# A change to a kernel

A Trainium2 kernel in raw Bass. Each change is traced through the code before it is run; then its result is given, and at the end why.

## The inputs

From the reference program:

~~~python
D_MODEL = 1024
BATCH = 1
SEQ = 256
DEPTH = 1
CONV_CH = D_MODEL
CONV_WIDTH = 31
N_HEADS = 16
HEAD_DIM = 64
ATTN_DIM = N_HEADS * HEAD_DIM
DILATION_GROUPS = ((128, 1), (512, 4), (2048, 16))
ATTN_BLOCK = 128
D_FF = 2816
FFN_CONV_WIDTH = 3
EPS = 1e-6
SPLITS = (2 * CONV_CH, 2 * CONV_CH + ATTN_DIM, 2 * CONV_CH + 2 * ATTN_DIM, 2 * CONV_CH + 3 * ATTN_DIM)
IN_COLS = 2 * CONV_CH + 3 * ATTN_DIM + 2 * D_MODEL
MLA_HEADS = 8
MLA_NOPE_DIM = 64
MLA_ROPE_DIM = 32
MLA_QK_DIM = MLA_NOPE_DIM + MLA_ROPE_DIM
MLA_V_DIM = 64
MLA_WIDTH = MLA_HEADS * MLA_V_DIM
MLA_Q_RANK = 384
MLA_KV_RANK = 256
ROPE_THETA = 10000.0
Q_BLOCK = 128
GLA_HEADS = 4
GLA_DV = D_MODEL // 2
GLA_DK = GLA_DV // 2
GLA_HEAD_K = GLA_DK // GLA_HEADS
GLA_HEAD_V = GLA_DV // GLA_HEADS
GLA_GATE_RANK = 16
GLA_GATE_TAU = 16.0
GLA_CHUNK = 64
D_FF_2 = -(-8 * D_MODEL // (3 * 256)) * 256
NORM_EPS = 1e-6
D_IN = sum(IN_SIZES)
_drawn_inputs = setup_inputs
def setup_inputs(seed=0):
    out = dict(first_inputs(seed))
    for name, value in second_inputs(seed + 1).items():
        if name != "x":
            out[name + "_2"] = value
    return out
def setup_inputs(seed=0):
    import zlib
    import numpy as np
    out = dict(_drawn_inputs(seed))
    spreads = {}
    factors = {'gate_b': 8.0,
     'conv_b': 2.963,
     'q_norm_g': 3.24,
     'k_norm_g': 2.852,
     'ffn_conv_b': 3.359,
     'ln_mix_2': 4.66,
     'mla_norm_cq_2': 8.0,
     'mla_norm_ckv_2': 8.0,
     'gla_b_gate_2': 5.179,
     'gla_norm_2': 8.0,
     'ln_ffn_2': 13.862,
     'final_norm_2': 8.072}
    for name, (base, spread) in spreads.items():
        noise = np.random.default_rng([zlib.crc32(name.encode()), seed]).standard_normal(out[name].shape)
        drawn = base * np.exp(spread * noise) if base else spread * noise
        out[name] = __import__('jax').numpy.asarray(drawn.astype(out[name].dtype))
    for name, factor in factors.items():
        out[name] = (out[name] * factor).astype(out[name].dtype)
    return out
~~~

## The kernel

This version passes the check below. Parts that the changes do not touch are left out, as marked.

~~~python
from contextlib import ExitStack
import numpy as np
import concourse.bass as bass
from concourse import mybir
# ... lines 5 to 10 stand in the diff
S = 256
D = 1024
KD = D // P
FT = 22
NH = 16
MH = 8
# ... lines 17 to 26 left out
TWO_PI = 2.0 * np.pi
C1 = 6.28125
C2 = float(np.float32(np.round((TWO_PI - C1) * 2 ** 19) / 2 ** 19))
C3 = float(np.float32(TWO_PI - C1 - C2))
PI_F = 3.1415925
MAGIC = 12582912.0
LEVELS = (0, 32, 16, 8, 4, 2, 1)
def rng(a, n=P):
    return list(range(a, a + n))
def stream_jobs():
    jobs = []
    def add(key, name, cols, kt):
        jobs.append((key, name, cols, kt))
# ... lines 40 to 93 left out
def place_jobs():
    at, out = 0, []
    for key, name, cols, kt in stream_jobs():
# ... lines 97 to 105 left out
def vec_at():
    at, out = 0, {}
# ... lines 108 to 115 left out
    for key, _, cols, kt, at in placed:
# ... lines 117 to 121 left out
    for key, (kt, at, w) in where.items():
# ... lines 123 to 194 left out
def two_blocks(nc, ws, x, vecs, pos, w_gate2, tabs, masks, out):
    V, NV = vec_at()
    _, n_chunks = place_jobs()
    WHERE, ENDS, USED, BLOCKS = milestones()
# ... lines 199 to 202 left out
    def last_chunk(key):
        kt, at, w = WHERE[key]
# ... lines 205 to 207 left out
    with ExitStack() as st:
        def sem(name):
            return st.enter_context(nc.semaphore(name))
        def sb(c, name, shape, dt=F32):
            return c.enter_context(nc.sbuf_tensor(name, shape, dt))
# ... lines 213 to 258 left out
        with ExitStack() as c:
# ... lines 260 to 266 left out
            gq = sb(c, "gq", [P, 2, S])
            gk = sb(c, "gk", [P, 2, S])
            og = sb(c, "og", [P, 4, S])
            glr = sb(c, "glr", [P, S])
            bc = sb(c, "bc", [P, 2, S])
            eb = sb(c, "eb", [P, 2, 2 * S])
            qL = sb(c, "qL", [P, 2, S])
            kL = sb(c, "kL", [P, 2, S])
            att = sb(c, "att", [P, 4, 512])
            kd = sb(c, "kd", [P, 2, S])
# ... lines 277 to 283 stand in the diff
                QH = sb(h, "QH", [P, MH, S])
            with ExitStack() as h:
                mh3 = sb(h, "mh3", [P, 3, 2, S], F32R)
        at, tmp = att[:, 0:2, :], att[:, 2:4, :]
        cm = tmp[:, 0, :]
        sS2 = cc[:, :, :].rearrange("p a s -> p (a s)")[:, 0:1152].rearrange("p (a s) -> p a s", a=3)
        sT2 = eb[:, :, :].rearrange("p a s -> p (a s)")[:, 0:768].rearrange("p (a s) -> p a s", a=2)
        sP2 = att[:, :, :].rearrange("p a s -> p (a s)")[:, 0:1152].rearrange("p (a s) -> p a s", a=3)
        gx, ge = eb[:, 0, :], eb[:, 1, :]
        bcf = bc[:, :, :].rearrange("p a s -> p (a s)")
        gqf = gq[:, :, :].rearrange("p a s -> p (a s)")
        gkf = gk[:, :, :].rearrange("p a s -> p (a s)")
        QL = [qL[:, :, :], go[:, 0:2, :]]
        KL = [kL[:, :, :], go[:, 2:4, :]]
        QLf = [q_.rearrange("p a s -> p (a s)") for q_ in QL]
        KLf = [k_.rearrange("p a s -> p (a s)") for k_ in KL]
        bv64 = bcf.rearrange("p (n w) -> p n w", w=64)
# ... lines 301 to 308 left out
        s_x = [sem("s_x0"), sem("s_x1")]
        s_vc, s_wg2, s_caus, s_msk, s_pos, s_out = (sem(n) for n in (
            "s_vc", "s_wg2", "s_caus", "s_msk", "s_pos", "s_out"))
        s_raw = [sem(f"s_raw{i}") for i in range(NRAW)]
        s_tb = [sem(f"s_tb{i}") for i in range(3)]
        s_hi, s_lov, s_log, s_mm = sem("s_hi"), sem("s_lov"), sem("s_log"), sem("s_mm")
        s_bank = [sem(f"s_bank{i}") for i in range(8)]
        s_con, s_cst, s_zero = sem("s_con"), sem("s_cst"), sem("s_zero")
        s_sq, s_add, s_sum, s_rms, s_nt, s_nhi, s_nlv, s_nlg = (sem(n) for n in (
            "s_sq", "s_add", "s_sum", "s_rms", "s_nt", "s_nhi", "s_nlv", "s_nlg"))
        s_xgh, s_xgl = sem("s_xgh"), sem("s_xgl")
        s_tapv, s_prod, s_tapg = sem("s_tapv"), sem("s_prod"), sem("s_tapg")
        s_hsq, s_hsum, s_hr, s_hsc = sem("s_hsq"), sem("s_hsum"), sem("s_hr"), sem("s_hsc")
        s_sc, s_max, s_exp, s_rec, s_nrm, s_tr, s_pv, s_ohi = (
            [sem(f"{n}{a}") for a in range(2)] for n in ("s_sc", "s_max", "s_exp", "s_rec", "s_nrm", "s_tr", "s_pv", "s_ohi"))
        s_ca, s_ctanh, s_cg, s_chi, s_clo = (sem(n) for n in ("s_ca", "s_ctanh", "s_cg", "s_chi", "s_clo"))
        s_mix, s_mixh, s_mixl = ([sem(f"{n}{a}") for a in range(2)] for n in ("s_mix", "s_mixh", "s_mixl"))
        s_t1, s_t2, s_row = sem("s_t1"), sem("s_t2"), sem("s_row")
        s_tanh, s_mul, s_gat, s_fhi, s_flg, s_flv = (
            [sem(f"{n}{a}") for a in range(2)] for n in ("s_tanh", "s_mul", "s_gat", "s_fhi", "s_flg", "s_flv"))
# ... lines 329 to 336 stand in the diff
        FROM = norm_counts()
        def on_gpsimd(c):
            return c < 64 and c % 4 == 3
        LOW = {}
        for c in range(n_chunks):
            n = c // 4 if c < 64 else 16
            LOW[c] = (s_log, c // 4 + 1) if on_gpsimd(c) else (s_lov, c + 1 - n)
        ACC = {i: px[3][:, S * (n % 2):S * (n % 2) + S] for n, i in enumerate(CONV_V)}
# ... lines 345 to 355 left out
        BANK, px_of = {}, {}
# ... lines 357 to 375 left out
        def _(e):
            uses, turn, seen = [0] * 8, {}, [-1]
            JOBS, SMALL, VALUES, LINEAR = (0, 1, 2, 3), (4, 5, 6), (7,), (4, 5, 6, 7)
            FEW = (0, 1, 2)
            def take(key, ring):
                n = turn[ring] = turn.get(ring, -1) + 1
                b = ring[n % len(ring)]
                if uses[b]:
                    e.wait_ge(s_bank[b], uses[b])
                uses[b] += 1
                BANK[key] = (s_bank[b], uses[b])
                px_of[key] = px[b]
                return px[b]
            def job(key, xs, ready=None, rings=None):
# ... lines 390 to 392 left out
                for k in range(kt):
# ... lines 394 to 401 left out
                    first, end = k == 0, k == kt - 1
# ... lines 403 to 415 left out
            def sums(inst, ring=SMALL):
# ... lines 417 to 425 left out
                e.matmul(b[:, 0:S], ones[:, :], sq[:, sq_slot(inst, n - 1), :], start=False, stop=True,
                         skip_group_check=True).then_inc(s_sum, 1)
# ... lines 428 to 452 left out
            def values_full(a, h, vt, sT_):
                j, par = h % 2, h % 2
# ... lines 455 to 460 left out
                e.matmul(b[:, P:S], v1, sT_[:, j, S:384], start=False, stop=(par == 1),
                         skip_group_check=True).then_inc(s_pv[a], 1)
# ... lines 463 to 543 left out
            job(("gq", 0), HX)
            b = take("dl", SMALL)
            e.wait_ge(s_glr, 1)
            e.wait_ge(s_wg2, 16)
            e.matmul(b[:, 0:S], wg2[64:80, 0:P], glr[64:80, :], start=True, stop=True, skip_group_check=True)
            e.matmul(b[:, S:2 * S], wg2[64:80, P:2 * P], glr[64:80, :], start=False, stop=True,
                     skip_group_check=True).then_inc(s_dl, 1)
            b = take("rk", SMALL)
            e.wait_ge(*BANK[("kr", 0), 0])
            e.matmul(b[:, 0:S], vc[0:64, V["sel"]:V["sel"] + P], glr[0:64, :], start=True, stop=True).then_inc(s_rk, 1)
            for key in (("gq", 1), ("gk", 0), ("gk", 1), ("gv", 0)):
# ... lines 555 to 576 stand in the diff
                e.wait_ge(s_dk, 1)
                for t in range(2):
                    for p_ in range(2):
                        m = e.transpose(b[:, t * S + p_ * P:t * S + p_ * P + P], KL[1][:, p_, t * P:t * P + P], ident[:, :])
                m.then_inc(s_tk, 1)
            def chunk_sums():
                bs = [take(("cu", ci), LINEAR) for ci in range(3)]
# ... lines 584 to 586 left out
                for ci in range(3):
                    o, t = 64 * (ci % 2), ci // 2
                    for p_ in range(2):
                        m = e.matmul(bs[ci][:, p_ * S:p_ * S + S], kd[o:o + 64, t, p_ * P:p_ * P + P],
                                     gv[o:o + 64, t, p_ * S:p_ * S + S], start=(p_ == 0), stop=True, skip_group_check=True)
                    m.then_inc(s_cu, 1)
            def linear_out():
# ... lines 594 to 600 stand in the diff
                        h = 2 * p_ + par
                        for t in range(2):
                            e.matmul(b[:, p_ * S + t * P:p_ * S + t * P + P], gv[:, t, h * P:h * P + P],
                                     at[:, par, (2 * p_ + t) * P:(2 * p_ + t) * P + P],
                                     start=(p_ == 0 and t == 0), stop=False, skip_group_check=True)
                    for p_ in range(2):
                        for ci in range(1, 4):
                            m = e.matmul(b[:, p_ * S + ci * 64:p_ * S + ci * 64 + 64], gs[o:o + 64, ci - 1, p_, :],
                                         qL[o:o + 64, p_, ci * 64:ci * 64 + 64], start=False, stop=True,
                                         skip_group_check=True)
                    m.then_inc(s_go, 1)
            def linear_sums():
                for pr in range(2):
                    b = take(("gs", pr), LINEAR)
                    e.wait_ge(s_gsq, 2 * pr + 2)
                    for n in range(2):
                        m = e.matmul(b[:, n * S:n * S + S], ones[:, :], sq[:, 2 * pr + n, :], start=(n == 0), stop=True,
                                     skip_group_check=True)
                    m.then_inc(s_gsm, 1)
            def linear(key):
# ... lines 621 to 623 left out
                elif n == 7:
                    turn_keys()
                elif n == 8:
                    chunk_sums()
                elif n == 10:
# ... lines 629 to 653 left out
            for n in range(MH + 5):
                if n < MH:
                    e.wait_ge(*BANK[("qh", n), 0])
                    e.wait_ge(*BANK[("kn", n // 2), 0])
                    if n == 0:
                        e.wait_ge(*BANK["rk"])
                        e.wait_ge(s_pad, 3)
# ... lines 661 to 682 left out
        def _(e):
# ... lines 684 to 695 left out
            def square(inst, i, tile):
                n, half, _ = NORMS[inst]
                to = sqa[:, half, :] if i == 0 else sq[:, sq_slot(inst, i), :]
                if i > NSQ:
                    e.wait_ge(s_add, FROM["add"][inst] + i - NSQ)
                e.activation(to, tile, ACT.Square).then_inc(s_sq, 1)
            def rms(inst, n):
                R = rst[:, NORMS[inst][2], 0:S]
                e.wait_ge(s_sum, FROM["sum"][inst] + 1)
                e.activation(R, px_of["sum", inst][:, 0:S], ACT.Ln, bias=vec("eps"), scale=1.0 / n).then_inc(
                    BANK["sum", inst][0], 1)
                e.wait_ge(*BANK["sum", inst])
                e.activation(R, R, ACT.Exp, scale=-0.5).then_inc(s_rms, 1)
            def high_tiles(inst, n, to, behind=None):
                for i in range(n):
# ... lines 711 to 713 left out
                    e.activation(to[:, i, 0, :], sq[:, nt_slot(inst, i), :], ACT.Copy).then_inc(s_nhi, 1)
            def copy_out(key, dst, scale=1.0):
                beside(key)
                e.wait_ge(s_mm, ENDS[key])
                e.activation(dst, px_of[key, 0][:, 0:S], ACT.Copy, scale=scale).then_inc(BANK[key, 0][0], 1)
            def copy_rows(key, dst):
                e.wait_ge(s_mm, ENDS[key])
                for t in range(2):
                    e.activation(dst[t], px_of[key, t][:, :], ACT.Copy).then_inc(BANK[key, t][0], 1)
# ... lines 723 to 734 left out
            def products(c):
                for i, j in TAPS_G.get(c, ()):
                    a, w = CI[:, i, j:j + S], cw5[:, j * 8 + i:j * 8 + i + 1]
                    if j == 0:
# ... lines 739 to 741 left out
                        e.activation(CA[:, i, :], a, ACT.Identity, scale=w, bias=vec("conv_b", i)).then_inc(s_prod, 1)
                    else:
# ... lines 744 to 747 left out
                        e.activation(ct[:, j % 4, :], a, ACT.Copy, scale=w).then_inc(s_prod, 1)
# ... lines 749 to 755 left out
            for i in range(KD):
# ... lines 757 to 761 left out
                e.activation(sg[:, i % 3, :], px_of[("ag", i), 0][:, 0:S], ACT.Tanh, scale=0.5).then_inc(
# ... lines 763 to 778 left out
            def gate(n):
# ... lines 780 to 782 left out
                e.activation(G[:, n % 8, :], px_of[("g", n), 0][:, 0:S], ACT.Tanh, scale=0.5, bias=hb[:, n:n + 1]).then_inc(
                    BANK[("g", n), 0][0], 1)
            def qkg(m):
# ... lines 786 to 789 left out
                if 0 <= m - 2 < 16:
# ... lines 791 to 794 left out
                    e.activation(R, px_of["hs", h][:, 0:S], ACT.Ln, bias=vec("eps"), scale=1.0 / 64).then_inc(
                        BANK["hs", h][0], 1)
                    e.wait_ge(*BANK["hs", h])
                    e.activation(R, R, ACT.Exp, scale=-0.5).then_inc(s_hr, 1)
# ... lines 799 to 801 left out
                if w in "qk":
# ... lines 803 to 805 left out
                    e.activation(QR[i % 4] if w == "q" else K[:, i, :], px_of[(w, i), 0][:, 0:S], ACT.Copy).then_inc(
# ... lines 807 to 819 left out
            def probs_out(a, h, sT_):
# ... lines 821 to 823 left out
                e.activation(sT_[:, h % 2, :], px_of["tr", a, h][:, 0:384], ACT.Copy).then_inc(BANK["tr", a, h][0], 1)
            def values_high(a, h, to):
                if h % 2:
                    e.wait_ge(s_pv[a], h + 1)
                    e.activation(to[:, h // 2, 0, :], px_of["pv", a, h // 2][:, 0:S], ACT.Copy).then_inc(s_ohi[a], 1)
# ... lines 829 to 839 left out
            def conv_high(i):
                e.wait_ge(s_cg, i + 1)
                e.wait_ge(s_mm, ENDS["g", 15])
                e.activation(hx[:, i, 0, :], CA[:, i, :], ACT.Copy, scale=vec("conv_norm_g", i)).then_inc(s_chi, 1)
            for i in range(KD):
# ... lines 845 to 858 left out
                for n in SILUS.get(i, ()):
# ... lines 860 to 863 left out
                    e.activation(sg[:, n % 3, :], CA[:, n, :], ACT.Tanh, scale=cg5[:, n:n + 1]).then_inc(s_ctanh, 1)
            def split_high(a, i, G, to, after):
                e.wait_ge(s_mix[a], i + 1)
                e.wait_ge(s_mm, after)
                e.activation(to, G[:, i, :], ACT.Copy).then_inc(s_mixh[a], 1)
# ... lines 869 to 871 left out
            def residual(key, i, inst, g, free):
# ... lines 873 to 876 left out
                if g:
                    e.wait_ge(s_mm, free)
                    e.activation(hx[:, i, 0, :], X[:, i, :], ACT.Copy, scale=vec(g, i)).then_inc(s_xgh, 1)
# ... lines 880 to 888 left out
            def ffn(f):
                kg, ku, kdn, inst, g, before, after, g_after = FFNS[f]
                keys = [(k, i) for i in range(FT) for k in (kg, ku)]
                def row(n):
# ... lines 893 to 907 left out
                    elif n >= 4:
                        e.wait_ge(s_mm, ENDS[keys[n]])
                        e.activation(buf, px_of[keys[n], 0][:, 0:S], ACT.Copy).then_inc(BANK[keys[n], 0][0], 1)
                def tanh(i):
# ... lines 912 to 914 left out
                    e.activation(tt[:, i % NB, :], ug[:, i % NB, :], ACT.Tanh, scale=0.5).then_inc(s_tanh[f], 1)
# ... lines 916 to 926 left out
                for n in range(4, 2 * FT):
                    beside(keys[n])
                    if n % 2 == 0:
                        if n == 4:
                            tanh(0)
                        elif n == 6:
# ... lines 933 to 940 left out
                for i in range(KD):
                    residual((kdn, i), i, after, g_after, ENDS[keys[-1]])
                    if f == 0 and i == 0:
                        rotary()
                    elif f == 0 and i == 4:
                        sines()
            ffn(0)
            e.wait_ge(s_mm, ENDS["dn", 7])
# ... lines 949 to 955 stand in the diff
                    rms("mix", D)
            high_tiles("mix", KD, hx, ("ckv", 0))
            for n in range(3):
                e.wait_ge(*BANK[("cq", n), 0])
                if n == 1:
                    e.wait_ge(s_nlv, FROM["nlv"]["cq"])
                elif n == 2:
# ... lines 963 to 971 left out
            e.activation(glr[64:80, :], px_of[("kr", 0), 0][64:80, 0:S], ACT.Copy).then_inc(s_glr, 1)
            rms("cq", 3 * P)
            high_tiles("cq", 3, cx[:, 0:3, :, :])
            copy_out(("gq", 0), gq[:, 0, :], 0.125)
            e.wait_ge(*BANK["dl"])
            e.activation(ge, gx, ACT.Abs).then_inc(s_da, 1)
            e.wait_ge(s_rk, 1)
            turned = px_of["rk"][:, 0:S].rearrange("p (a s) -> p a s", a=1)
            e.activation(KH[64:P, :, 0, :], turned[64:P].to_broadcast([64, 4, S]), ACT.Copy)
            e.activation(KH[0:64, :, 1, :], turned[0:64].to_broadcast([64, 4, S]), ACT.Copy).then_inc(BANK["rk"][0], 1)
            copy_out(("gq", 1), gq[:, 1, :], 0.125)
# ... lines 983 to 986 left out
            e.activation(ge, ge, ACT.Exp, scale=-1.0).then_inc(s_da, 1)
            e.wait_ge(s_da, 2)
            e.activation(ge, ge, ACT.Ln, bias=vec("one")).then_inc(s_da, 1)
            copy_out(("gk", 0), gk[:, 0, :])
            copy_out(("gk", 1), gk[:, 1, :])
            for c in range(first_chunk(("gv", 0)), last_chunk(("gv", 0)) + 1):
                highs(ahead(c) + 1)
            copy_rows(("gv", 0), [gv[:, t, :] for t in range(2)])
# ... lines 995 to 1007 stand in the diff
                             scale=1.0 / 16).then_inc(s_dec, 1)
            def linear(key):
                n = GLA_AFTER.get(key)
                if n is None:
                    return
                if n < 6:
                    factors(n + 1)
                elif n == 6:
                    decays()
                elif n == 7:
                    e.wait_ge(s_tk, 1)
                    e.activation(kd[:, :, :].rearrange("p a s -> p (a s)"), px_of["tk"][:, :], ACT.Copy).then_inc(
                        BANK["tk"][0], 1)
                elif n == 10:
                    for par in range(2):
                        e.wait_ge(s_go, par + 1)
                        e.activation(go[:, par, :], px_of["lo", par][:, 0:S], ACT.Copy)
                        e.activation(go[:, 2 + par, :], px_of["lo", par][:, S:2 * S], ACT.Copy).then_inc(
                            BANK["lo", par][0], 1)
                elif n == 11:
# ... lines 1028 to 1030 left out
                elif n == 12:
                    e.preload_act_table_set(LOG)
                    for pr in range(2):
                        R = rst[:, pr, :]
                        e.wait_ge(s_gsm, pr + 1)
                        e.activation(R, px_of["gs", pr][:, :], ACT.Ln, bias=vec("eps"), scale=1.0 / P).then_inc(
                            BANK["gs", pr][0], 1)
                        e.wait_ge(*BANK["gs", pr])
                        e.activation(R, R, ACT.Exp, scale=-0.5).then_inc(s_gr, 1)
# ... lines 1040 to 1048 left out
            for i in range(4):
# ... lines 1050 to 1052 left out
                e.activation(KH[64:P, i, 1, :], px_of[("kn", i), 0][64:P, 0:S], ACT.Copy).then_inc(BANK[("kn", i), 0][0], 1)
# ... lines 1054 to 1060 left out
            for i in range(4):
                beside(("og", i))
                e.wait_ge(s_mm, ENDS["og", i])
                e.activation(og[:, i, :], px_of[("og", i), 0][:, 0:S], ACT.Tanh, scale=0.5).then_inc(s_ogt, 1)
                linear(("og", i))
            def late(key):
                beside(key)
                if key[0] == "g2":
# ... lines 1069 to 1071 left out
                    e.activation(G[:, n % 8, :], px_of[key, 0][:, 0:S], ACT.Tanh, scale=0.5).then_inc(BANK[key, 0][0], 1)
# ... lines 1073 to 1075 left out
            for n in range(MH + 5):
# ... lines 1077 to 1083 left out
                if n == 4:
                    e.wait_ge(s_dk, 2)
# ... lines 1086 to 1094 left out
            for n, i in enumerate((2, 5)):
                e.wait_ge(s_og, n + 1)
                e.activation(X[:, i, :], X[:, i, :], ACT.Copy, scale=vec("final_norm_2", i)).then_inc(s_oa, 1)
        @block.vector
        def _(e):
            made = [0]
            def lows(c):
                while made[0] <= c:
# ... lines 1103 to 1109 left out
                    e.tensor_tensor(wlo[:, n % NSL, :], raw[:, n % NRAW, :], whi[:, n % NSL, :], ALU.subtract).then_inc(
# ... lines 1111 to 1123 left out
            def low_tile(inst, i, to):
                if i % 2 == 0:
                    e.wait_ge(s_nhi, FROM["nhi"][inst] + i + 1)
                    e.tensor_tensor(to[:, i, 1, :], sq[:, nt_slot(inst, i), :], to[:, i, 0, :], ALU.subtract).then_inc(
# ... lines 1128 to 1209 left out
            def values_low(a, i, to):
                e.wait_ge(s_ohi[a], i + 1)
                e.tensor_tensor(to[:, i, 1, :], px_of["pv", a, i][:, 0:S], to[:, i, 0, :], ALU.subtract).then_inc(
# ... lines 1213 to 1228 left out
            def conv_low(i):
                e.wait_ge(s_chi, i + 1)
                e.scalar_tensor_tensor(out=hx[:, i, 1, :], in0=CA[:, i, :], scalar=vec("conv_norm_g", i),
                                       in1=hx[:, i, 0, :], op0=ALU.mult, op1=ALU.subtract).then_inc(s_clo, 1)
# ... lines 1233 to 1273 left out
            def low_gained(i, inst, g, free):
                e.wait_ge(s_xgh, FROM["xgh"][inst] + i + 1)
                e.wait_ge(s_mm, free)
                e.scalar_tensor_tensor(out=hx[:, i, 1, :], in0=X[:, i, :], scalar=vec(g, i), in1=hx[:, i, 0, :],
                                       op0=ALU.mult, op1=ALU.subtract).then_inc(s_xgl, 1)
            for i in range(KD):
                residual(("wo", i), i, "n2", "norm2_g", ENDS["co", 7])
            def rotary(n):
# ... lines 1282 to 1287 left out
                elif n == 1:
                    e.tensor_scalar(ang, r0, vec("inv"), None, ALU.mult).then_inc(s_rot, 1)
                elif n == 2:
                    e.tensor_scalar(kf, ang, 1.0 / TWO_PI, MAGIC, ALU.mult, ALU.add).then_inc(s_rot, 1)
                elif n == 3:
                    e.tensor_scalar(kf, kf, MAGIC, None, ALU.subtract).then_inc(s_rot, 1)
# ... lines 1294 to 1296 left out
                elif n == 7:
                    e.tensor_scalar(kf, ang, vec("over"), -TWO_PI, ALU.is_gt, ALU.mult).then_inc(s_rot, 1)
                elif n == 8:
                    e.scalar_tensor_tensor(out=r1, in0=kf, scalar=vec("shift"), in1=ang, op0=ALU.add,
                                           op1=ALU.add).then_inc(s_rot, 1)
                elif n == 9:
                    e.tensor_scalar(r1, r1, PI_F, -PI_F, ALU.min, ALU.max).then_inc(s_rot, 1)
                else:
                    e.wait_ge(s_sin, 1)
                    e.tensor_scalar(rope[:, 0, :], rope[:, 0, :], vec("sgn"), None, ALU.mult).then_inc(s_rot, 1)
# ... lines 1307 to 1310 left out
            def ffn(f):
# ... lines 1312 to 1341 left out
                def low(i):
                    e.wait_ge(s_fhi[f], i + 1)
                    e.tensor_tensor(fx[:, i, 1, :], tt[:, i % NB, :], fx[:, i, 0, :], ALU.subtract).then_inc(s_flv[f], 1)
# ... lines 1345 to 1376 left out
            def latent(n, key):
                e.wait_ge(s_mm, ENDS[key])
                e.tensor_tensor(cc[:, n, :], px_of[key, 0][:, 0:S], rst[:, 0, 0:S], ALU.mult).then_inc(BANK[key, 0][0], 1)
# ... lines 1380 to 1401 left out
            b = px_of[("kr", 0), 0]
            e.tensor_tensor(glr[0:64, :], b[0:64, 0:S], rope[0:64, 0, :], ALU.mult).then_inc(BANK[("kr", 0), 0][0], 1)
            norm("cq", cc[:, 0:3, :], "mla_norm_cq_2", cx[:, 0:3, :, :])
            beside(("gq", 0))
            e.wait_ge(s_dl, 1)
            for i in range(2):
                m = e.tensor_scalar(gx[:, i * S:i * S + S], px_of["dl"][:, i * S:i * S + S], vec("gla_b_gate_2", i), None,
                                    ALU.add)
            m.then_inc(BANK["dl"][0], 1)
            beside(("gq", 1))
            norm("ckv", cc[:, 3:5, :], "mla_norm_ckv_2", cx[:, 3:5, :, :])
            beside(("gk", 0))
            e.wait_ge(s_da, 3)
            e.scalar_tensor_tensor(out=gx, in0=gx, scalar=0.0, in1=ge, op0=ALU.min, op1=ALU.subtract).then_inc(s_ds, 1)
            e.wait_ge(s_ds, 1)
            e.wait_ge(s_con, 9)
# ... lines 1418 to 1453 stand in the diff
                    return
# ... lines 1455 to 1467 stand in the diff
                    e.tensor_tensor(KLf[1], gkf, eb[:, 1, :], ALU.mult).then_inc(s_dk, 1)
                    e.wait_ge(s_dec, 2)
                    e.wait_ge(s_pr, 7)
                    e.tensor_tensor(qL[:, :, :].rearrange("p a s -> p (a s)"), gqf, eb[:, 0, :], ALU.mult).then_inc(s_dk, 1)
                elif n == 9:
                    e.wait_ge(s_dec, 3)
                    for ci in range(3):
                        e.wait_ge(s_cu, ci + 1)
                        if ci:
                            e.wait_ge(*BANK["cu", ci - 1])
                        for p_ in range(2):
                            for hf in range(2):
                                r = slice(64 * hf, 64 * hf + 64)
                                U = px_of["cu", ci][r, p_ * S + hf * P:p_ * S + hf * P + P]
                                if ci == 0:
                                    m = e.tensor_copy(gs[r, 0, p_, :], U)
                                else:
                                    m = e.scalar_tensor_tensor(
                                        out=gs[r, ci, p_, :], in0=gs[r, ci - 1, p_, :], scalar=ebl[r, p_, ci:ci + 1], in1=U,
                                        op0=ALU.mult, op1=ALU.add)
                        m.then_inc(BANK["cu", ci][0], 1)
                elif n in (13, 14):
                    pr = n - 13
                    e.wait_ge(s_gr, pr + 1)
                    for k in range(2):
                        h = 2 * pr + k
                        e.scalar_tensor_tensor(out=go[:, h, :], in0=go[:, h, :], scalar=vec("gla_norm_2"),
                                               in1=rst[:, pr, k * S:k * S + S], op0=ALU.mult, op1=ALU.mult).then_inc(s_gn, 1)
                elif n == 15:
                    for h in (0, 2):
# ... lines 1498 to 1504 stand in the diff
                if h == 0:
                    e.wait_ge(s_pad, 2)
                e.tensor_tensor(QH[:, h, :], px_of[("qh", h), 0][:, 0:S], rope[:, 1 + h % 2, :], ALU.mult).then_inc(
                    BANK[("qh", h), 0][0], 1)
                linear(("qh", h))
            for i in range(4):
# ... lines 1511 to 1514 left out
            for i in range(4):
                beside(("og", i))
                e.wait_ge(s_ogt, i + 1)
                e.scalar_tensor_tensor(out=og[:, i, :], in0=og[:, i, :], scalar=1.0, in1=px_of[("og", i), 0][:, 0:S],
                                       op0=ALU.add, op1=ALU.mult).then_inc(BANK[("og", i), 0][0], 1)
                linear(("og", i))
            def late(key):
# ... lines 1522 to 1524 left out
                else:
# ... lines 1526 to 1528 left out
                    e.scalar_tensor_tensor(out=GB2[:, i, :], in0=GB2[:, i, :], scalar=1.0, in1=px_of[key, 0][:, 0:S],
# ... lines 1530 to 1556 left out
        def _(e):
            made = [0]
            def lows(c):
                while made[0] <= c:
# ... lines 1561 to 1567 left out
                    e.tensor_tensor(wlo[:, n % NSL, :], raw[:, n % NRAW, :], whi[:, n % NSL, :], ALU.subtract).then_inc(
# ... lines 1569 to 1572 left out
            def low_tiles(inst, to, behind=None):
                for i in range(1, NORMS[inst][0], 2):
# ... lines 1575 to 1577 left out
                    e.tensor_tensor(to[:, i, 1, :], sq[:, nt_slot(inst, i), :], to[:, i, 0, :], ALU.subtract).then_inc(
# ... lines 1579 to 1649 left out
            def split_low(a, i, G, to, hi, after):
                e.wait_ge(s_mixh[a], i + 1)
                e.tensor_tensor(to, G[:, i, :], hi, ALU.subtract).then_inc(s_mixl[a], 1)
# ... lines 1653 to 1656 left out
            def plain_rows():
                e.wait_ge(s_mul[0], FT)
                e.memset(rope[0:64, 1, :], 96.0 ** -0.5).then_inc(s_pad, 1)
                e.memset(rope[64:P, 2, :], 96.0 ** -0.5).then_inc(s_pad, 1)
                e.wait_ge(s_pad, 2)
            def ffn(f):
# ... lines 1663 to 1668 left out
                def low(i):
                    e.wait_ge(s_fhi[f], i + 1)
                    e.tensor_tensor(fx[:, i, 1, :], tt[:, i % NB, :], fx[:, i, 0, :], ALU.subtract).then_inc(s_flg[f], 1)
# ... lines 1672 to 1678 left out
                product(FT - 1)
                if f == 0:
                    plain_rows()
                for i in range(KD):
                    add_square(after, i)
            ffn(0)
# ... lines 1685 to 1690 stand in the diff
            low_tiles("mix", hx, ("ckv", 0))
# ... lines 1692 to 1719 stand in the diff
                e.tensor_tensor(go[:, h, :], go[:, h, :], og[:, h, :], ALU.mult).then_inc(s_gg, 1)
            for h in (1, 3):
                e.wait_ge(s_gph, h + 1)
                e.tensor_tensor(cx[:, h, 1, :], go[:, h, :], cx[:, h, 0, :], ALU.subtract).then_inc(s_gpg, 1)
            for i in range(KD):
                split_low(1, i, GA2, MX[i][1], MX[i][0], ENDS["go", 7])
# ... lines 1726 to 1732 left out
        def _(e):
# ... lines 1734 to 1742 left out
            def table(h):
                if h >= 3:
                    e.wait_ge(*BANK["sc", 0, h - 3])
                e.dma_start(tb[:, h % 3, :], tabs[h]).then_inc(s_tb[h % 3], 16)
# ... lines 1747 to 1765 left out
def shape_constants():
    p = np.arange(P)[:, None]
    d = P + p - np.arange(S)[None, :]
    count = ((d >= 0) & (d <= 128)).astype(np.float64) + ((d >= 0) & (d % 4 == 0)) + ((d >= 0) & (d % 16 == 0))
    lc = np.where(count > 0, np.log(np.maximum(count, 1)), NEG)
    tabs = np.empty((NH + 1, P, S), np.float32)
    for h in range(NH):
        slope = 2.0 ** (-8.0 * (h + 1) / NH)
# ... lines 1774 to 1792 stand in the diff
    a = {k: np.ascontiguousarray(v) for k, v in inputs.items()}
    placed, n_chunks = place_jobs()
    ws = np.zeros((n_chunks, P, CW), np.float32)
    for _, name, cols, kt, at in placed:
        w = a[name][0]
        n = len(cols)
        for k in range(kt):
            b = at + k * (n // P)
            o = b % CB * P
            ws[b // CB, :, o:o + n] = w[k * P:(k + 1) * P][:, cols]
    tabs, ms, inv, sgn, over, shift = shape_constants()
    V, NV = vec_at()
    vecs = np.zeros((P, NV), np.float32)
    def put(name, rows):
        vecs[:, V[name]:V[name] + rows.shape[0]] = rows.T
    for name in ("norm1_g", "gate_b", "conv_b", "conv_norm_g", "norm2_g", "ffn_conv_b", "ln_mix_2", "mla_norm_cq_2",
                 "mla_norm_ckv_2", "gla_b_gate_2", "gla_norm_2", "ln_ffn_2", "final_norm_2", "conv_w", "ffn_conv_w"):
        put(name, a[name].reshape(-1, P))
    put("qg", np.concatenate([a["q_norm_g"][0]] * 2)[None])
    put("kg", np.concatenate([a["k_norm_g"][0]] * 2)[None])
    put("inv", inv[None])
    put("sgn", sgn[None])
    put("over", over[None])
    put("shift", shift[None])
    put("eps", np.full((1, P), EPS, np.float32))
    put("one", np.ones((1, P), np.float32))
    put("sel", np.tile(np.eye(32, dtype=np.float32), (4, 4)))
    xs = np.ascontiguousarray(a["x"][0].T.reshape(KD, P, S).transpose(1, 0, 2).reshape(P, KD * S))
# ... lines 1821 to 1832 left out
~~~

## The check

Each version is built for the chip and then run in the instruction-level simulator with its race detector on. The run must end, and the outputs must be finite and agree with the reference within bounds. A version can fail by a data race, a semaphore race, a deadlock, NaN or inf, wrong values, a read of memory that it has not written, or a refusal by the build. The simulator fills memory that was never written with NaN and refuses most reads of bytes that still belong to an earlier tile. The race detector takes semaphore waits and drains, with what follows from them, as order. Queue order serves between TensorE's matmuls and transposes, except in the row-tile case below; on another engine it does not order a compute instruction's write after an earlier compute instruction's read, whatever the distance. It also counts as data races, when nothing orders them, two engines on one PSUM bank and 32-partition quadrant, reads included; two matmuls from different row tiles of one tiling mode into one bank and quadrant; and two Pool instructions in which different Q7 cores both read or both write the same 16 partitions, the cores being counted from each operand's start partition. A wait on an engine's compute instruction covers its earlier compute instructions. Most reads of SBUF or PSUM bytes last written under another tensor's name are refused, padding included.

## Change 1, to the kernel above

~~~diff
--- before.py
+++ after.py
@@ -5,6 +5,7 @@
 F32 = mybir.dt.float32
 F32R = mybir.dt.float32r
 I32 = mybir.dt.int32
+U32 = mybir.dt.uint32
 ALU = mybir.AluOpType
 ACT = mybir.ActivationFunctionType
 P = 128
@@ -277,7 +278,7 @@
             gs = sb(c, "gs", [P, 3, 2, P])
             ebl = sb(c, "ebl", [P, 2, 4])
             go = sb(c, "go", [P, 4, S])
-            msk = sb(c, "msk", [P, 7, P])
+            msk = sb(c, "msk", [P, P + 6 * 64])
             mx2 = sb(c, "mx2", [P, MH, 8])
             ax2 = sb(c, "ax2", [P, 4, 2, S], F32R)
             with ExitStack() as h:
@@ -329,8 +330,8 @@
         s_rot, s_sin, s_glr, s_rk, s_dl, s_da, s_ds = (sem(n) for n in (
             "s_rot", "s_sin", "s_glr", "s_rk", "s_dl", "s_da", "s_ds"))
         s_pad = sem("s_pad")
-        s_fs, s_fa, s_fe, s_kl, s_ql, s_pr, s_la, s_dec, s_dk, s_tk, s_cu, s_go = (sem(n) for n in (
-            "s_fs", "s_fa", "s_fe", "s_kl", "s_ql", "s_pr", "s_la", "s_dec", "s_dk", "s_tk", "s_cu", "s_go"))
+        s_fs, s_fe, s_ql, s_pr, s_dec, s_dk, s_tk, s_cu, s_go = (sem(n) for n in (
+            "s_fs", "s_fe", "s_ql", "s_pr", "s_dec", "s_dk", "s_tk", "s_cu", "s_go"))
         s_gsq, s_gsm, s_gr, s_ogt, s_gn, s_gg, s_gph, s_gpv, s_gpg = (sem(n) for n in (
             "s_gsq", "s_gsm", "s_gr", "s_ogt", "s_gn", "s_gg", "s_gph", "s_gpv", "s_gpg"))
         s_ov, s_og, s_oa = sem("s_ov"), sem("s_og"), sem("s_oa")
@@ -555,22 +556,24 @@
                 job(key, HX)
             def products(n):
                 if n == 0:
-                    q_, k_ = gq, gk
-                else:
-                    q_, k_ = QL[n % 2], KL[n % 2]
-                bs = [take(("pr", n, par), LINEAR) for par in range(2)]
-                if n == 0:
+                    bs = [take(("pr", 0, par), LINEAR) for par in range(2)]
                     for key in (("gq", 0), ("gq", 1), ("gk", 0), ("gk", 1)):
                         e.wait_ge(*BANK[key, 0])
                 else:
+                    b = take(("pr", n), LINEAR)
                     e.wait_ge(s_ql, n)
-                    e.wait_ge(s_kl, n)
                 for par in range(2):
                     o = 64 * par
                     for i in range(4):
                         p_, t = i // 2, i % 2
-                        m = e.matmul(bs[par][:, i * P:i * P + P], k_[o:o + 64, p_, t * P:t * P + P],
-                                     q_[o:o + 64, p_, t * P:t * P + P], start=(i == 0), stop=True, skip_group_check=True)
+                        if n == 0:
+                            m = e.matmul(bs[par][:, i * P:i * P + P], gk[o:o + 64, p_, t * P:t * P + P],
+                                         gq[o:o + 64, p_, t * P:t * P + P], start=(i == 0), stop=True,
+                                         skip_group_check=True)
+                        else:
+                            m = e.matmul(b[:, (4 * par + i) * 64:(4 * par + i) * 64 + 64],
+                                         KL[n % 2][o:o + 64, p_, t * P:t * P + P], QLf[n % 2][o:o + 64, i * 64:i * 64 + 64],
+                                         start=(i + par == 0), stop=True, skip_group_check=True)
                 m.then_inc(s_pr, 1)
             def turn_keys():
                 b = take("tk", LINEAR)
@@ -594,7 +597,7 @@
                 bs = [take(("lo", par), LINEAR) for par in range(2)]
                 e.wait_ge(*BANK["cu", 2])
                 e.wait_ge(s_dk, 2)
-                e.wait_ge(s_la, 12)
+                e.wait_ge(*BANK["pr", 6])
                 for par in range(2):
                     b, o = bs[par], 64 * par
                     for p_ in range(2):
@@ -949,7 +952,7 @@
             e.wait_ge(s_sin, 1)
             e.dma_start(wg2[64:80, :], w_gate2).then_inc(s_wg2, 16)
             e.dma_start(caus[:, :], tabs[NH]).then_inc(s_caus, 16)
-            e.dma_start(msk[:, :, :], masks.rearrange("p (l i) -> p l i", l=7)).then_inc(s_msk, 16)
+            e.dma_start(msk[:, :], masks).then_inc(s_msk, 16)
             for n, key in enumerate((("cq", 0), ("cq", 1), ("cq", 2), ("ckv", 0))):
                 beside(key)
                 if n == 0:
@@ -995,13 +998,10 @@
             def factors(n):
                 E = eb[:, n % 2, :]
                 e.wait_ge(s_fs, n)
-                e.activation(E, E, ACT.Abs).then_inc(s_fa, 1)
-                e.wait_ge(s_fa, n)
-                e.activation(E, E, ACT.Exp, scale=-1.0 / 16).then_inc(s_fe, 1)
+                e.activation(E, E, ACT.Exp, scale=1.0 / 16).then_inc(s_fe, 1)
             def decays():
                 e.wait_ge(s_fs, 7)
                 e.activation(eb[:, 1, :], eb[:, 1, :], ACT.Exp, scale=-1.0 / 16).then_inc(s_dec, 1)
-                e.wait_ge(s_kl, 6)
                 e.wait_ge(s_ql, 6)
                 e.activation(eb[:, 0, :], bcf, ACT.Exp, scale=1.0 / 16).then_inc(s_dec, 1)
                 e.activation(ebl[:, :, :].rearrange("p a c -> p (a c)"), last64.rearrange("p n w -> p (n w)"), ACT.Exp,
@@ -1418,36 +1418,49 @@
             e.tensor_tensor_scan(bcf, cm, gx, 0.0, ALU.mult, ALU.add).then_inc(s_ds, 1)
             beside(("gk", 1))
             beside(("gv", 0))
+            def halves(t, n):
+                v = t.rearrange("p (n w) -> p n w", w=2 * LEVELS[n])
+                return v[:, :, 0:LEVELS[n]], v[:, :, LEVELS[n]:2 * LEVELS[n]]
             def factors(n):
                 s = LEVELS[n]
-                bv = bcf.rearrange("p (n w) -> p n w", w=2 * s)
+                first, second = halves(bcf, n)
+                to_first, to_second = halves(eb[:, n % 2, :], n)
+                border = first[:, :, s - 1:s].to_broadcast([P, 512 // (2 * s), s])
                 if n == 1:
                     e.wait_ge(s_ds, 2)
-                if n > 2:
-                    e.wait_ge(s_kl, n - 2)
-                e.tensor_tensor(eb[:, n % 2, :].rearrange("p (n w) -> p n w", w=2 * s), bv,
-                                bv[:, :, s - 1:s].to_broadcast([P, 512 // (2 * s), 2 * s]), ALU.subtract).then_inc(s_fs, 1)
-            def scaled_queries(n):
+                e.tensor_tensor(to_first, border, first, ALU.subtract)
+                e.tensor_tensor(to_second, second, border, ALU.subtract).then_inc(s_fs, 1)
+            def scaled_halves(n):
                 e.wait_ge(s_fe, n)
                 if n == 1:
-                    e.wait_ge(*BANK[("gq", 1), 0])
+                    for key in (("gq", 0), ("gq", 1), ("gk", 0), ("gk", 1)):
+                        e.wait_ge(*BANK[key, 0])
+                    e.wait_ge(s_pad, 5)
                 if n >= 2:
                     e.wait_ge(s_pr, n - 1)
-                e.tensor_tensor(QLf[n % 2], gqf, eb[:, n % 2, :], ALU.mult).then_inc(s_ql, 1)
+                s = LEVELS[n]
+                first, second = halves(eb[:, n % 2, :], n)
+                e.tensor_tensor(halves(KLf[n % 2], n)[0], halves(gkf, n)[0], first, ALU.mult)
+                e.tensor_tensor(QLf[n % 2][:, 0:S].rearrange("p (n w) -> p n w", w=s), halves(gqf, n)[1], second,
+                                ALU.mult).then_inc(s_ql, 1)
             def level_add(n):
-                mb = msk[:, n:n + 1, :].to_broadcast([P, 4, P])
                 e.wait_ge(s_pr, n + 1)
                 if n == 0:
                     e.wait_ge(s_msk, 16)
-                for par in range(2):
-                    bt = px_of["pr", n, par][:, :].rearrange("p (a i) -> p a i", a=4)
-                    to = at if n == 0 else tmp
-                    if n == 1:
-                        e.wait_ge(s_ds, 2)
-                    elif n > 1:
-                        e.wait_ge(s_la, 2 * (n - 2) + par + 1)
-                    e.tensor_tensor(to[:, par, :].rearrange("p (a i) -> p a i", a=4), bt, mb, ALU.mult).then_inc(
-                        BANK["pr", n, par][0], 1)
+                    mb = msk[:, 0:P].rearrange("p (a i) -> p a i", a=1).to_broadcast([P, 4, P])
+                    for par in range(2):
+                        e.tensor_tensor(at[:, par, :].rearrange("p (a i) -> p a i", a=4),
+                                        px_of["pr", 0, par][:, :].rearrange("p (a i) -> p a i", a=4), mb,
+                                        ALU.mult).then_inc(BANK["pr", 0, par][0], 1)
+                else:
+                    s = LEVELS[n]
+                    for par in range(2):
+                        e.wait_ge(*BANK["pr", 0, par])
+                    mb = msk[:, P + 64 * (n - 1):P + 64 * n].bitcast(U32).rearrange("p (a n w) -> p a n w", a=1, w=s)
+                    to = at.rearrange("p q (a n w) -> p (q a) n w", a=4, w=2 * s)[:, :, :, s:2 * s]
+                    e.copy_predicated(to, mb.to_broadcast([P, 8, 64 // s, s]),
+                                      px_of["pr", n][:, :].rearrange("p (a n w) -> p a n w", a=8, w=s)).then_inc(
+                                          BANK["pr", n][0], 1)
             def linear(key):
                 n = GLA_AFTER.get(key)
                 if n is None:
@@ -1455,13 +1468,12 @@
                 if n < 6:
                     factors(n + 1)
                 elif n == 6:
-                    e.wait_ge(s_kl, 5)
                     e.tensor_tensor(eb[:, 1, :].rearrange("p (n w) -> p n w", w=64), bv64,
                                     last64.to_broadcast([P, 8, 64]), ALU.subtract).then_inc(s_fs, 1)
                 if n < 8:
                     level_add(n - 1)
                 if n < 6:
-                    scaled_queries(n + 1)
+                    scaled_halves(n + 1)
                 elif n == 6:
                     e.wait_ge(s_dec, 1)
                     e.wait_ge(s_pr, 6)
@@ -1498,7 +1510,7 @@
                         e.wait_ge(s_gph, h + 1)
                         e.tensor_tensor(cx[:, h, 1, :], go[:, h, :], cx[:, h, 0, :], ALU.subtract).then_inc(s_gpv, 1)
             factors(1)
-            scaled_queries(1)
+            scaled_halves(1)
             for h in range(MH):
                 beside(("qh", h))
                 e.wait_ge(s_mm, ENDS["qh", h])
@@ -1685,6 +1697,8 @@
             e.wait_ge(s_mm, ENDS["dn", 7])
             e.wait_ge(s_sin, 1)
             e.memset(mv[:, :, :, 1, :], 0.0).then_inc(s_pad, 1)
+            for n in range(2):
+                e.memset(KLf[n], 0.0).then_inc(s_pad, 1)
             e.memset(cm, 1.0).then_inc(s_con, 1)
             e.wait_ge(s_con, 8)
             e.memset(cm.rearrange("p (a b) -> p a b", b=64)[:, :, 0:1], 0.0).then_inc(s_con, 1)
@@ -1692,28 +1706,6 @@
             add_square("cq", 1)
             low_tiles("cq", cx[:, 0:3, :, :])
             low_tiles("ckv", cx[:, 3:5, :, :])
-            def scaled_keys(n):
-                e.wait_ge(s_fe, n)
-                if n == 1:
-                    e.wait_ge(*BANK[("gk", 1), 0])
-                    e.wait_ge(*BANK[("gk", 0), 0])
-                if n >= 2:
-                    e.wait_ge(s_pr, n - 1)
-                e.tensor_tensor(KLf[n % 2], gkf, eb[:, n % 2, :], ALU.mult).then_inc(s_kl, 1)
-            def level_sum(n):
-                for par in range(2):
-                    e.wait_ge(*BANK["pr", n, par])
-                    if n == 1:
-                        e.wait_ge(*BANK["pr", 0, par])
-                    else:
-                        e.wait_ge(s_la, 2 * (n - 2) + par + 1)
-                    e.tensor_tensor(at[:, par, :], at[:, par, :], tmp[:, par, :], ALU.add).then_inc(s_la, 1)
-            scaled_keys(1)
-            for n in range(1, 8):
-                if n < 6:
-                    scaled_keys(n + 1)
-                if n > 1:
-                    level_sum(n - 1)
             for h in range(4):
                 e.wait_ge(s_gn, h + 1)
                 e.wait_ge(*BANK[("og", h), 0])
@@ -1774,19 +1766,18 @@
         tabs[h] = np.where(count > 0, lc - slope * d, NEG)
     tabs[NH] = np.where(d >= 0, 0.0, NEG)
     j, i = np.arange(P)[:, None], np.arange(P)[None, :]
-    ms = np.zeros((P, 7, P), np.float32)
-    for n, s in enumerate(LEVELS):
-        if s == 0:
-            ms[:, n] = j == i
-        else:
-            ms[:, n] = (j // (2 * s) == i // (2 * s)) & (j % (2 * s) < s) & (i % (2 * s) >= s)
+    ms = [(j == i).astype(np.float32)]
+    for s in LEVELS[1:]:
+        m = (j // (2 * s) == i // (2 * s)) & (j % (2 * s) < s)
+        ms.append(m[:, i[0] % (2 * s) >= s].astype(np.float32))
+    ms = np.concatenate(ms, 1)
     half = np.arange(16, dtype=np.float32) / np.float32(16)
     inv = (np.float32(1.0) / (np.float32(10000.0) ** half)).astype(np.float32)
     q = np.arange(P)
     cosine = q % 64 < 32
     sgn = np.where(~cosine & (q % 32 < 16), -1.0, 1.0).astype(np.float32)
     over, shift = (np.where(cosine, np.pi / 2, v).astype(np.float32) for v in (100.0, 0.0))
-    return tabs, ms.reshape(P, 7 * P), inv[q % 16], sgn, over, shift
+    return tabs, ms, inv[q % 16], sgn, over, shift
 def kernel(**inputs):
     import concourse.bacc as bacc
     from concourse.bass_utils import run_bass_kernel_spmd
~~~

### Trace

1. Hunks in order.
 - `U32` is added.
 - `msk` goes from [P,7,P] to [P,512]; 128 + 6*64 = 512.
 - Semaphores `s_fa`, `s_kl`, `s_la` go.
 - TensorE `products(n)`: level 0 keeps two banks. Levels 1 to 6 take one bank `("pr", n)` and write eight blocks of 64 columns.
 - `linear_out` waits on `BANK["pr", 6]` in place of `s_la` 12.
 - The mask DMA copies `masks` whole.
 - ScalarE `factors` drops Abs; `decays` drops the wait `s_kl` 6.
 - VectorE: `factors` writes two halves of `eb`, `scaled_halves` writes half of KL and a compact QL, and `level_add` uses `copy_predicated` into `at`.
 - GpSimd: two memsets of `KLf` are added, and `scaled_keys`/`level_sum` are removed.
 - The host packs the masks.

2. `msk`. The host builds 128 diagonal columns, then 64 columns for each of six levels, 512 in all. SBUF use falls by 384*4 = 1536 bytes per partition. The DRAM declaration of `masks` is in lines left out; nothing rests on it here.

3. `products`, level 0. `bs` has two banks. par 0 reads partitions 0:64 into `bs[0]`, and par 1 reads 64:128 into `bs[1]`. The two row groups never share a bank, so this level closes.

4. `products`, level 1. One `b = take(("pr", n), LINEAR)`.
 - par=0, i=0: stationary `KL[1][0:64, 0, 0:128]`, moving `QLf[1][0:64, 0:64]`, output `b[:, 0:64]`, start=True. K=64 at row 0, M=128, so all four quadrants are written.
 - par=0, i=3: output `b[:, 192:256]`.
 - par=1, i=0: stationary `KL[1][64:128, 0, 0:128]`, output `b[:, 256:320]`. K=64 at row 64, M=128, the same four quadrants.
 - par=1, i=3: output `b[:, 448:512]`.
 The eight outputs make 512 fp32 words, exactly one 2 KiB bank.

5. Is anything between par=0, i=3 and par=1, i=0? The loop has no `wait_ge`; the only increment is `m.then_inc(s_pr, 1)` after the last matmul. The two matmuls have the same 64x128 tile shape and sit in different row tiles (0 and 64). Does queue order serve? It does between TensorE's matmuls and transposes, except across row tiles of one tiling mode that write one bank and quadrant. The Trainium skill's PSUM page says that different row tiles may not access one bank at the same time, and reports a collision error when they write one bank and quadrant. Disjoint columns do not help, since the conflict is per bank and quadrant. Levels 3 and 6 run the same loop with the same pair. The old `bs[par]` kept the row tiles apart, and that separation is gone. This is a data race on every schedule.

6. Do `has_written` bits spoil the values? Only the first matmul has start=True. It clears the bits of the whole bank over all quadrants; later blocks overwrite their own columns. The values would be right without the collision.

7. `linear_out` and `chunk_sums` still use `bs[par]` and `bs[ci]`, so K=64 matmuls of different row tiles fall in different banks there.

8. Could it deadlock before that? `scaled_halves(1)` waits `s_pad` 5. `plain_rows` gives 2, the `mv` memset 1, the two KL memsets 2: five. GpSimd issues these before its norm tiles and none of them waits on the linear stage. PE `products(1)` waits `s_ql` 1, which `scaled_halves(1)` gives before the `qh` loop. `level_add(n)` waits `s_pr` n+1. `BANK["pr", 6]` is met by `level_add(6)` at step n=7, before the tenth. No cycle appears in the printed lines.

9. `eb` reuse. `factors(n+1)` overwrites the slot that `scaled_halves(n-1)` read on VectorE. `scaled_halves(n)` waited `s_fe` n, which follows `s_fs` n, whose instruction was issued after `scaled_halves(n-1)`; a wait covers earlier instructions of that engine. For n=6, the write of `eb[:,1]` follows `scaled_halves(6)`, which waited `s_fe` 6. Ordered. `decays` rewrites `eb[:,0]` after `s_ql` 6, which covers both products of level 6.

10. Values. `border - first` and `second - border` replace minus the absolute difference. `bc` sums nonpositive terms, `min(gx,0) - ln(1+..)`, so both differences are negated magnitudes except where `cm` resets the scan. It resets at multiples of 64, and the largest pair spans 64, so no reset falls inside one. The scale 1/16 is therefore right.

11. Unwritten keys. Level 1 writes only first halves of KL, and the second halves are zeros from the memset. Later levels leave finite stale keys there, and the mask `j % (2*s) < s` discards their rows. QL columns 0:256 are all written. KL[1] and `qL` are rewritten whole later, at n=6, after `s_pr` 6 and 7.

12. `copy_predicated`: output `at` is fp32 in SBUF, the data is in PSUM as the only PSUM tensor input, and the mask is a uint32 view in SBUF, with 1.0 bits nonzero. Shapes are [P,8,64//s,s] on all three. Level 0 finishes first through `BANK["pr", 0, par]`. Each level writes disjoint cells of `at`. For PE, `linear_out` waits `BANK["pr", 6]`, whose increment covers the earlier copies on VectorE.

13. Weighing. The fault is in `products(1)`: K=64 matmuls from row tiles 0 and 64 write one bank and all its quadrants with no wait between them. It is certain, first met at level 1, and no earlier failure shows. The forecast is a data race by PSUM bank conflict between row tiles.

Verdict before the run: it fails with a data race (chance of passing: 4 in 100).

### Result

The version failed with a data race.

~~~text
PsumBankConflict: PSUM bank conflict (core 0): PE WRITE(px6) and the earlier PE WRITE(px6) both use PSUM bank 6, partitions 0-31, and nothing orders them: the earlier instruction is PE instruction #3878 and engine PE is only synchronized with PE instructions through #3839. PSUM collision: two Tensor Engine matmuls from different row tiles (stationary operands at SBUF partitions 0 and 64, tiling mode 64x128) write the same PSUM bank quadrant (partitions 0-127 and 0-127) without ordering. The PE array runs different row tiles of one tiling mode concurrently; on trn2 this is NRT error 1004 (PSUM_COLLISION) at 4 or more fp32 columns per matmul and silently wrong sums at 1-2 columns.
Prior Instruction I-4518 :  PE Matmult out=[dt.float32@px6_set+192:[[512, 128], [1, 64]]] in=[dt.float32@go_set+192:[[1024, 64], [1, 64]], dt.float32@go_set+896:[[1024, 64], [1, 128]]] start_tensor_calc=False stop_tensor_calc=True tile_size=(64, 128) tile_position=(0, 0) 
Current Instruction I-4519 :  PE Matmult out=[dt.float32@px6_set+256:[[512, 128], [1, 64]]] in=[dt.float32@go_set+65536:[[1024, 64], [1, 64]], dt.float32@go_set+66048:[[1024, 64], [1, 128]]] start_tensor_calc=False stop_tensor_calc=True tile_size=(64, 128) tile_position=(64, 0) 
  Fil
~~~

## Trying a fix

Step 5 found this fault. PE #3878 is par 0, i=3 (tile position (0, 0), px6+192) and the current I-4519 is par 1, i=0 (position (64, 0), px6+256), with PE synchronized only through #3839. The repair gives each row tile its own bank from level 1 on, as level 0 has; `level_add` and `linear_out` follow the new keys.

~~~diff
--- before.py
+++ after.py
@@ -556,10 +556,9 @@
                 job(key, HX)
             def products(n):
+                bs = [take(("pr", n, par), LINEAR) for par in range(2)]
                 if n == 0:
-                    bs = [take(("pr", 0, par), LINEAR) for par in range(2)]
                     for key in (("gq", 0), ("gq", 1), ("gk", 0), ("gk", 1)):
                         e.wait_ge(*BANK[key, 0])
                 else:
-                    b = take(("pr", n), LINEAR)
                     e.wait_ge(s_ql, n)
                 for par in range(2):
@@ -572,7 +571,7 @@
                                          skip_group_check=True)
                         else:
-                            m = e.matmul(b[:, (4 * par + i) * 64:(4 * par + i) * 64 + 64],
+                            m = e.matmul(bs[par][:, i * 64:i * 64 + 64],
                                          KL[n % 2][o:o + 64, p_, t * P:t * P + P], QLf[n % 2][o:o + 64, i * 64:i * 64 + 64],
-                                         start=(i + par == 0), stop=True, skip_group_check=True)
+                                         start=(i == 0), stop=True, skip_group_check=True)
                 m.then_inc(s_pr, 1)
             def turn_keys():
@@ -598,5 +597,5 @@
                 e.wait_ge(*BANK["cu", 2])
                 e.wait_ge(s_dk, 2)
-                e.wait_ge(*BANK["pr", 6])
+                e.wait_ge(*BANK["pr", 6, 1])
                 for par in range(2):
                     b, o = bs[par], 64 * par
@@ -1455,11 +1454,11 @@
                 else:
                     s = LEVELS[n]
+                    mb = msk[:, P + 64 * (n - 1):P + 64 * n].bitcast(U32).rearrange("p (a n w) -> p a n w", a=1, w=s)
                     for par in range(2):
-                        e.wait_ge(*BANK["pr", 0, par])
-                    mb = msk[:, P + 64 * (n - 1):P + 64 * n].bitcast(U32).rearrange("p (a n w) -> p a n w", a=1, w=s)
-                    to = at.rearrange("p q (a n w) -> p (q a) n w", a=4, w=2 * s)[:, :, :, s:2 * s]
-                    e.copy_predicated(to, mb.to_broadcast([P, 8, 64 // s, s]),
-                                      px_of["pr", n][:, :].rearrange("p (a n w) -> p a n w", a=8, w=s)).then_inc(
-                                          BANK["pr", n][0], 1)
+                        e.wait_ge(*BANK["pr", n - 1, par])
+                        to = at[:, par, :].rearrange("p (a n w) -> p a n w", a=4, w=2 * s)[:, :, :, s:2 * s]
+                        e.copy_predicated(to, mb.to_broadcast([P, 4, 64 // s, s]),
+                                          px_of["pr", n, par][:, 0:S].rearrange("p (a n w) -> p a n w", a=4, w=s)).then_inc(
+                                              BANK["pr", n, par][0], 1)
             def linear(key):
                 n = GLA_AFTER.get(key)
~~~

Each bank now takes matmuls of one row tile per level, and a reuse waits for its release by `level_add`. The bank ring returns to two takes per level, as in the passing kernel, so no new deadlock is expected. Waiting for level n-1 also orders the overlapping access patterns of successive copies into `at`. The remaining risk is a fault that the collision hid: the KL memsets, the mask view or its four-dimensional pattern. Chance of passing: 84 in 100.

The patched version passed the check.

The run confirms that a bank for each row tile at every level removes the collision; the patched version was not run on a chip. The patch cures the fault. From level 1 on it takes a second bank and a second copy per level, so it gives back that part of the change, but it keeps the packed masks, half-width queries and predicated copies. The wait on level n-1 in `level_add` was not run alone, so its need is not proven. No other place needs mending in the printed lines.

## Why change 1 failed

The deciding rule comes from the check's description and the Trainium skill's PSUM page: different row tiles of one tiling mode may not write one bank and quadrant at the same time, and TensorE queue order does not serve between them. Before the change, `bs[par]` gave each row tile its own bank.

A chip would be harmed: that page reports error 1004 for such writes at four or more fp32 columns, and these have 64.

The trace in hindsight. The forecast was right, and step 5 decided it. Recounted: 8 blocks of 64 make 512 columns, the mask shrinks by 384*4 = 1536 bytes, and `s_pad` reaches 2 + 1 + 2 = 5.

Step 12 is thin. Its "disjoint cells" holds for the cells that the mask selects, but the output patterns of levels 1 and 2 both cover columns 48:64. Besides `s_pr`, the failing version waits there only on the level 0 banks, while the patched version waits on `BANK["pr", n - 1, par]`. Whether the failing version's wait would have sufficed was not run. Step 8 leans on left-out dispatch lines. The failing run settles only the bank sharing; the passing run bears out the values and the absence of a deadlock for the patched version as a whole.

To carry over. When a change brings matmuls from different row tiles of one tiling mode, such as K=64 matmuls with operands at partitions 0 and 64, into one PSUM bank, check that no two row tiles write one bank and quadrant without a wait or an explicit drain between them, even at disjoint columns.
